# A change to a kernel

A Trainium2 kernel in Tile for eight cores. Each change is traced through the code before it is run; then its result is given, and at the end why.

## The inputs

From the reference program:

~~~python
D_MODEL = 2048
BATCH = 1
SEQ = 256
DEPTH = 1
CHUNK = 64
N_BRANCH = 4
BRANCH_WIDTH = D_MODEL // 2
POOL_WIDTH = BRANCH_WIDTH
POOL_WINDOWS = (2, 4, 8, 16)
POOL_GROUP = POOL_WIDTH // len(POOL_WINDOWS)
SSD_INNER = BRANCH_WIDTH
SSD_HEADDIM = 64
SSD_HEADS = SSD_INNER // SSD_HEADDIM
SSD_STATE = 128
SSD_GROUPS = 4
SSD_HPG = SSD_HEADS // SSD_GROUPS
SSD_CONV = 4
SSD_CONV_DIM = SSD_INNER + 2 * SSD_GROUPS * SSD_STATE
SSD_NORM_GROUPS = SSD_GROUPS
HGRN_KDIM = 128
HGRN_HEADS = BRANCH_WIDTH // HGRN_KDIM
HGRN_VDIM = BRANCH_WIDTH // HGRN_HEADS
HGRN_KEY_WIDTH = HGRN_HEADS * HGRN_KDIM
HGRN_VAL_WIDTH = HGRN_HEADS * HGRN_VDIM
MEM_TOKENS = 256
MEM_HEADS = 4
MEM_WIDTH = BRANCH_WIDTH
MEM_HEAD_DIM = MEM_WIDTH // MEM_HEADS
IN_SPLITS = (POOL_WIDTH, SSD_INNER, SSD_CONV_DIM, SSD_HEADS,
             HGRN_KEY_WIDTH, HGRN_KEY_WIDTH, HGRN_VAL_WIDTH, HGRN_VAL_WIDTH,
             MEM_WIDTH, N_BRANCH * D_MODEL)
IN_COLS = sum(IN_SPLITS)
N_EXPERTS = 64
~~~

The reference program's inputs, by name, type and shape, before any split over the cores:

~~~text
x: bfloat16 [1, 256, 2048]
mem: bfloat16 [1, 256, 2048]
w_in: bfloat16 [1, 2048, 17424]
conv_w: bfloat16 [1, 4, 2048]
conv_b: bfloat16 [1, 2048]
dt_bias: bfloat16 [1, 16]
a_log: bfloat16 [1, 16]
d_skip: bfloat16 [1, 16]
ssd_norm: bfloat16 [1, 1024]
pool_w: bfloat16 [1, 4, 256, 256]
pool_scale: bfloat16 [1, 1024]
hgrn_lb: bfloat16 [1, 1024]
hgrn_norm: bfloat16 [1, 128]
w_mem_kv: bfloat16 [1, 2048, 2048]
w_branch: bfloat16 [1, 4, 1024, 2048]
w_o: bfloat16 [1, 2048, 2048]
ln1_g: bfloat16 [1, 2048]
ln1_b: bfloat16 [1, 2048]
w_router: bfloat16 [1, 2048, 64]
router_bias: bfloat16 [1, 64]
w_exp_gate: bfloat16 [1, 64, 2048, 256]
w_exp_up: bfloat16 [1, 64, 2048, 256]
w_exp_down: bfloat16 [1, 64, 256, 2048]
w_sh_gate: bfloat16 [1, 2048, 256]
w_sh_up: bfloat16 [1, 2048, 256]
w_sh_down: bfloat16 [1, 256, 2048]
ln2_g: bfloat16 [1, 2048]
ln2_b: bfloat16 [1, 2048]
~~~

## The kernel

This version passes the check below. Parts that the changes do not touch are left out, as marked.

~~~python
import numpy as np
import concourse.bass as bass
from concourse import mybir
F32 = mybir.dt.float32
F16 = mybir.dt.float16
BF = mybir.dt.bfloat16
U8 = mybir.dt.uint8
ACT = mybir.ActivationFunctionType
ALU = mybir.AluOpType
AX = mybir.AxisListType
GROUPS = [list(range(8))]
CORES = ("core_a", "core_b", "hbm")
# ... lines 13 to 15 left out
CAP = 64
# ... lines 17 to 31 left out
def _consts(nc):
    c = {}
    eye = np.eye(128, dtype=np.float32)
    c["idb"] = nc.inline_tensor(_bf16(eye), name="c_idb")
    c["idh"] = nc.inline_tensor(eye.astype(np.float16), name="c_idh")
    s = np.arange(128)[:, None]
    t = np.arange(128)[None, :]
    masks = []
    for m in LEVELS[1:]:
        same = (s // (2 * m)) == (t // (2 * m))
# ... lines 42 to 44 left out
    c["masks"] = nc.inline_tensor(mk, name="c_masks")
# ... lines 46 to 53 left out
    c["strict"] = nc.inline_tensor(_bf16(st), name="c_strict")
# ... lines 55 to 62 left out
    c["poolA"] = nc.inline_tensor(A.astype(np.float16), name="c_poolA")
    io = np.broadcast_to(np.arange(CAP, dtype=np.float32)[None, :], (128, CAP)).copy()
    c["iota"] = nc.inline_tensor(io, name="c_iota")
    return c
def kernel(tc, ins, outs):
    nc = tc.nc
    C = _consts(nc)
    pid = nc.partition_id()
    V, S, G, T = nc.vector, nc.scalar, nc.gpsimd, nc.tensor
    out = outs[0][0]
    with tc.manual_schedule(engines={mybir.EngineType.PE}), tc.sbuf_pool(name="cst", bufs=1) as cp, tc.sbuf_pool(name="wts", bufs=12) as wp, \
            tc.sbuf_pool(name="act", bufs=1) as ap, \
            tc.psum_pool(name="pb", bufs=6) as pb, tc.psum_pool(name="pbig", bufs=1) as pbig:
        def bank(dt=F32, cols=512):
            return pb.tile([128, cols], dt, name="bank")
        def wslot():
            return wp.tile([128, 4160], BF, name="w")
        S.preload_act_table_set("natural_log_exp_and_others")
        big = []
        def after(a, b, sync=True):
            tc.add_manual_dep(a.ins, b.ins.name,
                              mybir.DependencyInfo(mybir.DependencyClass.Sync if sync else mybir.DependencyClass.NoSync,
                                                   mybir.DependencyReason.DATA), reason="order")
        def bigload(out_, in_):
            ins_ = nc.sync.dma_start(out=out_, in_=in_)
            if len(big) >= INFLIGHT:
# ... lines 89 to 99 stand in the diff
        xr = ins["x"][0].rearrange("(t p) d -> p t d", p=128)
        for h in range(2):
            bigload(x_sb[:, :, h * 1024:(h + 1) * 1024], xr[:, :, h * 1024:(h + 1) * 1024])
        w_in = ins["w_in"][0]
        wir = w_in.rearrange("(k p) c -> p k c", p=128)
        col0 = pid * 1024 + (pid // 4) * 16
        wA = []
# ... lines 107 to 113 stand in the diff
        head = pid // 2
        wkr = ins["w_mem_kv"][0].rearrange("(k p) c -> p k c", p=128)
        w_k = load3(wkr[:, :, bass.ds(head * 256, 256)], 16)
        n_wv = len(big)
        w_v = load3(wkr[:, :, bass.ds(head * 256 + 1024, 256)], 16)
        w_q = load3(wir[:, :, bass.ds(head * 256 + 8208, 256)], 16)
        n_g0 = len(big)
        w_g = [load3(wir[:, :, bass.ds(pid * 256 + 9232 + n * 2048, 256)], 16) for n in range(4)]
        wr = cp.tile([128, 16, 64], BF, name="wr")
        bigload(wr[:], ins["w_router"][0].rearrange("(k p) c -> p k c", p=128))
        pws = wslot()
        pwt = pws[:, 0:2048].rearrange("p (g j c) -> p g j c", g=4, j=2)
        bigload(pwt.rearrange("p g j c -> p (g j) c"), ins["pool_w"][0].rearrange("g (j p) c -> p (g j) c", p=128))
        wshg = pws[:, 2048:3072].rearrange("p (w k c) -> p w k c", w=2, k=16)
        bigload(wshg[:, 0], ins["w_sh_gate"][0].rearrange("(p k) c -> p k c", p=128))
        bigload(wshg[:, 1], ins["w_sh_up"][0].rearrange("(p k) c -> p k c", p=128))
# ... lines 130 to 148 stand in the diff
        G.dma_start(out=prm[8:24, :], in_=ins["ln1_g"].rearrange("o (r p) -> (o r) p", p=128))
        G.dma_start(out=prm[24:40, :], in_=ins["ln1_b"].rearrange("o (r p) -> (o r) p", p=128))
        G.dma_start(out=prm[40:56, :], in_=ins["ln2_g"].rearrange("o (r p) -> (o r) p", p=128))
        G.dma_start(out=prm[56:72, :], in_=ins["ln2_b"].rearrange("o (r p) -> (o r) p", p=128))
        G.dma_start(out=prm[72:80, :], in_=ins["ssd_norm"].rearrange("o (r p) -> (o r) p", p=128))
        cwr = ins["conv_w"][0]
        G.dma_start(out=prm[80:84, :], in_=cwr[:, bass.ds(pid * 128, 128)])
        G.dma_start(out=prm[84:88, :], in_=cwr[:, bass.ds(pid * 128 + 1024, 128)])
# ... lines 157 to 162 stand in the diff
        dsk = cp.tile([128, 1], BF, name="dsk")
        for h in range(2):
            G.dma_start(out=dsk[h * 64:(h + 1) * 64, :],
                        in_=ins["d_skip"][0, bass.ds(pid * 2 + h, 1)].partition_broadcast(64))
        rb = cp.tile([32, 64], BF, name="rb")
        G.dma_start(out=rb[:], in_=ins["router_bias"][0, :].partition_broadcast(32))
        eps = cp.tile([128, 1], F32, name="eps")
# ... lines 170 to 184 stand in the diff
                for k in range(4):
                    for t in range(2):
                        T.transpose(pv[:, k, t * 128:(t + 1) * 128], src[:, t, (q * 4 + k) * 128:(q * 4 + k + 1) * 128], idb[:])
                if q % 2 == 0:
# ... lines 189 to 202 stand in the diff
                for ct in range(8):
                    T.matmul(accs[ct // 2][:, (ct % 2) * 256:(ct % 2) * 256 + 256], wA[i][:, k, ct * 128:(ct + 1) * 128],
                             xT[:, kt, :], start=False, stop=last, skip_group_check=True)
                for t in range(2):
                    T.matmul(dtp[:, t * 16:(t + 1) * 16], xT[:, kt, t * 128:(t + 1) * 128], wA[i][:, k, 1024:1040],
                             start=False, stop=last, skip_group_check=True)
        for b in range(4):
            o = a_src[:, 2 * b:2 * b + 2, 0:256]
            i_ = accs[b][:].rearrange("p (s c) -> p s c", s=2)
            if b % 2 == 0:
                V.tensor_copy(o, i_)
            else:
                S.copy(o, i_)
        a_done = V.tensor_copy(a_src[:, :, 256:264].bitcast(F32).rearrange("p s (t h) -> p s t h", t=2),
                      dtp[:, 0:32].rearrange("p (t s h) -> p s t h", t=2, h=2))
        with tc.collective(replica_groups=GROUPS, shared_outs=[a_rx[:]], sems=1) as cc:
            n = cc.remote_dma_broadcast_einops(a_rx[:].bitcast(F32), a_src[:].bitcast(F32), remote_sem=cc.sems[0], rearrange="R p S f -> S p R f")
            cc.wait_inc(cc.sems[0], n, acquire=[a_rx[:]])
        after(big[n_wv], a_done)
        U_, Z_, XS_, BC_, Q_, F_, I_, GG_ = [a_rx[:, r, 0:256] for r in range(8)]
        dtr = a_rx[:, 3, 256:264].bitcast(F32).rearrange("p (t h) -> p t h", t=2)
# ... lines 224 to 240 stand in the diff
        dskf = ap.tile([128, 1], F32, name="dskf")
        V.tensor_copy(dskf[:], dsk[:])
        xh = ap.tile([128, 16, 128], BF, name="xh", tag="HW")
        V.tensor_copy(xh[:], xT[:, :, bass.ds((V.partition_id() % 2) * 128, 128)])
        kT = ap.tile([128, 2, 256], F16, name="kT", tag="KT")
        vm = ap.tile([128, 2, 256], F16, name="vm", tag="VM")
        qT = ap.tile([128, 2, 128], F16, name="qT", tag="qT")
        ps = bank()
# ... lines 249 to 251 left out
        S.copy(kT[:].rearrange("p c m -> p (c m)"), ps[:])
        cvb = []
        for j, src in ((1, BC_), (0, XS_)):
            ps = bank()
            for sh in range(4):
                T.matmul(ps[:, sh:256], dg[:, j, 3 - sh, :], src[:, 0:256 - sh], start=sh == 0, stop=sh == 3, skip_group_check=True)
            cvb.append(ps)
        cs = ap.tile([128, 2, 256], F32, name="cs", tag="EM")
        bch = ap.tile([128, 256], F16, name="bch", tag="bch")
        xsh = ap.tile([128, 256], F16, name="xsh")
        def conv_silu(j, dst):
            S.activation(cs[:, j, :], cvb[j][:, 0:256], ACT.Exp, scale=-1.0, bias=ncb[:, 1 - j:2 - j])
            S.activation(cs[:, j, :], cs[:, j, :], ACT.Ln, bias=one[:, 0:1])
# ... lines 265 to 271 stand in the diff
            cc.wait_inc(cc.sems[0], n, acquire=[bca[:]])
        lf = ap.tile([128, 256], F32, name="lf", tag="LF")
        S.activation(lf[:], F_, ACT.Exp, scale=-1.0)
        S.activation(lf[:], lf[:], ACT.Ln, bias=one[:, 0:1])
        kf = ap.tile([128, 256], F32, name="kf", tag="kf")
# ... lines 277 to 282 stand in the diff
        S.activation(sg[:], sg[:], ACT.Exp, scale=-1.0)
        G.tensor_scalar(kf[:], kf[:], -1.0, 1.0, ALU.mult, ALU.add)
        qf = ap.tile([128, 256], F32, name="qf", tag="qf")
        G.tensor_tensor(qf[:], Q_, sg[:, 1, :], ALU.mult)
        ee = ap.tile([128, 6, 256], F32, name="ee", tag="B4")
        for j, m in enumerate(LEVELS):
            nb = 128 // m
            bv = bb[:].rearrange("p (n s m) -> p n s m", s=2, m=m)
            ev = ee[:, j, :].rearrange("p (n s m) -> p n s m", s=2, m=m)
            mid = bv[:, :, 0, m - 1:m].broadcast_to([128, nb, m])
            V.tensor_tensor(ev[:, :, 1, :], mid, bv[:, :, 1, :], ALU.subtract)
            V.tensor_tensor(ev[:, :, 0, :], bv[:, :, 0, :], mid, ALU.subtract)
            if j == 2:
                S.activation(ee[:, 0:3, :], ee[:, 0:3, :], ACT.Exp)
        S.activation(ee[:, 3:6, :], ee[:, 3:6, :], ACT.Exp)
        b4 = ap.tile([128, 256], F32, name="b4", tag="b4t")
        b4v = bb[:].rearrange("p (n m) -> p n m", m=4)
        V.tensor_tensor(b4[:].rearrange("p (n m) -> p n m", m=4), b4v, b4v[:, :, 0:1].broadcast_to([128, 64, 4]), ALU.subtract)
        e4 = ap.tile([128, 2, 256], F32, name="e4", tag="E4")
        S.activation(e4[:, 0, :], b4[:], ACT.Exp, scale=-1.0)
        S.activation(e4[:, 1, :], b4[:], ACT.Exp)
        conv_silu(1, xsh[:])
        zs = ap.tile([128, 256], F32, name="zs", tag="zs")
        G.tensor_tensor(zs[:], Z_, sg[:, 0, :], ALU.mult)
        gs = ap.tile([128, 256], F32, name="gs", tag="gs")
        G.tensor_tensor(gs[:], GG_, sg[:, 2, :], ALU.mult)
        ps = bank(F16, 1024)
        for t in range(2):
            T.transpose(ps[:, t * 128:(t + 1) * 128], U_[:, t * 128:(t + 1) * 128], idh[:])
            T.transpose(ps[:, (2 + t) * 128:(3 + t) * 128], I_[:, t * 128:(t + 1) * 128], idh[:])
        uv = ap.tile([128, 4, 128], F16, name="uv")
        V.tensor_copy(uv[:].rearrange("p c m -> p (c m)"), ps[:, 0:512])
        ps = bank()
        for c in range(2):
            for k in range(16):
                T.matmul(ps[:, c * 256:(c + 1) * 256], mT[:, k, c * 128:(c + 1) * 128], w_v[:, k, :], start=k == 0, stop=k == 15)
        S.copy(vm[:].rearrange("p c m -> p (c m)"), ps[:])
        ps = bank()
# ... lines 321 to 340 stand in the diff
        T.matmul(psc[:, 2:4], U32, ad[:, 1, :], start=False, stop=True)
        nacs = ap.tile([128, 2, 2], F32, name="nacs")
        V.tensor_scalar(nacs[:].rearrange("p t h -> p (t h)"), psc[:, 0:4], -1.0, None, ALU.mult)
        psb = bank()
        for h in range(2):
            o = psb[:, h * 256:(h + 1) * 256]
            T.matmul(o, adb[:, 0, h, :], f32c[:, 0:2, :], start=True, stop=False)
            T.matmul(o[:, 128:256], adb[:, 1, h, :], U32, start=False, stop=True)
        pst = bank(F16, 1024)
        for t in range(2):
            T.transpose(pst[:, t * 128:(t + 1) * 128], xsh[:, t * 128:(t + 1) * 128], idh[:])
        pbv = psb[:].rearrange("p (h t c) -> p h t c", h=2, t=2)
        em = ap.tile([128, 2, 3, 128], F32, name="em", tag="EM")
        V.tensor_tensor(em[:, :, 0, :], pbv[:, :, 0, :], NEG.unsqueeze(1).broadcast_to([128, 2, 128]), ALU.add)
        V.tensor_tensor(em[:, :, 2, :], pbv[:, :, 1, :], NEG.unsqueeze(1).broadcast_to([128, 2, 128]), ALU.add)
        for h in range(2):
            S.activation(em[:, h, 0, :], em[:, h, 0, :], ACT.Exp, bias=nacs[:, 0, h:h + 1])
            S.activation(em[:, h, 1, :], pbv[:, h, 1, :], ACT.Exp, bias=nacs[:, 0, h:h + 1])
            S.activation(em[:, h, 2, :], em[:, h, 2, :], ACT.Exp, bias=nacs[:, 1, h:h + 1])
        xd = ap.tile([128, 2, 128], F16, name="xd")
# ... lines 361 to 364 left out
        ps = bank()
# ... lines 366 to 390 left out
        ps = bank()
# ... lines 392 to 424 left out
        ps = bank(F16, 1024)
# ... lines 426 to 433 left out
        ps = bank()
# ... lines 435 to 439 left out
        yb = ap.tile([128, 8, 2, 256], F16, name="yb", tag="B3")
        def gather(dst, src):
            with tc.collective(replica_groups=GROUPS, shared_outs=[dst[:]], sems=1) as cc:
                n = cc.remote_dma_broadcast_einops(dst[:].rearrange("p r n t -> p r (n t)"), src[:].rearrange("p n t -> p (n t)"),
                                                   remote_sem=cc.sems[0], repeat="R p f -> S p R f")
                cc.wait_inc(cc.sems[0], n, acquire=[dst[:]])
# ... lines 446 to 448 left out
        for h, py in ((0, psy), (1, psy2)):
            o = py[h * 64:(h + 1) * 64, 0:256]
# ... lines 451 to 458 left out
        for h, py in ((0, psy), (1, psy2)):
            r = slice(h * 64, (h + 1) * 64)
            V.scalar_tensor_tensor(ysd[r, :], xsh[r, :], dskf[r, 0:1], py[r, 0:256], ALU.mult, ALU.add)
        gate_mm(1, 1, gp1)
        gate_act(1, gp1)
        po = bank()
# ... lines 465 to 471 stand in the diff
        gp2 = bank()
        gate_mm(2, 0, gp2)
        pm = bank()
        T.matmul(pm[:, 0:256], ONE32, osq[:], start=True, stop=True)
        rs = ap.tile([128, 256], F32, name="rs", tag="b4t")
        S.activation(rs[:], pm[:, 0:256], ACT.Ln, scale=1.0 / 128.0, bias=eps[:, 0:1])
        S.activation(rs[:], rs[:], ACT.Exp, scale=-0.5)
        V.tensor_tensor(y12[:, 1, :], og[:], rs[:], ALU.mult)
        gather(yb, y12)
# ... lines 481 to 486 left out
        xo = ap.tile([128, 16, 2, 16], BF, name="xo", tag="xo")
        vp = V.partition_id()
        for j in range(2):
            V.tensor_copy(xo[:, :, j, :], xT[:, :, bass.ds(vp * 16 + j * 128, 16)])
        yp = ap.tile([128, 8, 256], F16, name="yp", tag="BCA")
# ... lines 492 to 510 left out
        def branch(n, step):
# ... lines 512 to 519 left out
            else:
                tmp = ap.tile([128, 2, 256], F32, name="tmp", tag="E4")
                for d in range(2):
                    V.tensor_tensor(tmp[:, d], pv[:, d], gl[:, 2 * n + d, :], ALU.mult)
                    V.tensor_tensor((mgh if step == 3 else mg)[:, d], mg[:, d], tmp[:, d], ALU.add)
        branch(3, 0)
        branch(0, 1)
        yf = ap.tile([128, 8, 256], F16, name="yf", tag="SG")
        fac = ap.tile([128, 4, 256], F32, name="fac", tag="AS")
        sq32 = ap.tile([128, 8, 256], BF, name="sq32", tag="AR")
        S.activation(sq32[:, 0:4], yb[:, 0:4, 0, :], ACT.Square)
        V.tensor_tensor(sq32[:, 4:8], yb[:, 4:8, 0, :], yb[:, 4:8, 0, :], ALU.mult)
        branch(2, 2)
        for g in range(0, 4, 2):
            ps = bank()
            for gg in range(2):
                for j in range(2):
                    T.matmul(ps[:, gg * 256:(gg + 1) * 256], strict[:, 1, :], sq32[:, 2 * (g + gg) + j, :], start=j == 0, stop=j == 1)
            fv = fac[:, g:g + 2, :].rearrange("p g t -> p (g t)")
# ... lines 539 to 569 stand in the diff
            S.activation(sq[:], pre[:], ACT.Square)
            V.tensor_reduce(st[:, 0:32], pvt, AX.X, ALU.add)
            V.tensor_reduce(st[:, 32:64], sq[:].rearrange("p (d t) -> p t d", d=16), AX.X, ALU.add)
            pl = bank()
            T.matmul(pl[:, 0:64], ONE32, st[:], start=True, stop=True)
            mu = ap.tile([128, 64], F32, name="lnmu")
            V.tensor_scalar(mu[:], pl[:, 0:64], 1.0 / 2048.0, None, ALU.mult)
            m2 = ap.tile([128, 32], F32, name="lnm2")
            V.tensor_tensor(m2[:], mu[:, 0:32], mu[:, 0:32], ALU.mult)
            V.tensor_tensor(mu[:, 32:64], mu[:, 32:64], m2[:], ALU.subtract)
            V.tensor_scalar(mu[:, 32:64], mu[:, 32:64], 0.0, None, ALU.max)
# ... lines 581 to 590 stand in the diff
                T.matmul(ps[:], idh[:], rx[:, r, :], start=r == 0, stop=r == 7)
            return ps
        ps = sum_parts(prx)
# ... lines 594 to 625 stand in the diff
        for g in range(8):
            V.max(g8[:, g, :], ch[:, g * 8:(g + 1) * 8])
        gsc = ap.tile([32, 8], F32, name="gsc")
        V.tensor_tensor(gsc[:], g8[:, :, 0], g8[:, :, 1], ALU.add)
# ... lines 630 to 633 left out
        V.tensor_scalar(gm[:, 1, :], gm[:, 0, :], 1.0, 1e4, ALU.subtract, ALU.mult)
        cm = ap.tile([32, 8, 8], F32, name="cm")
        V.tensor_tensor(cm[:], ch[:].rearrange("p (g e) -> p g e", g=8), gm[:, 0, :].unsqueeze(2).broadcast_to([32, 8, 8]), ALU.mult)
        V.tensor_tensor(cm[:], cm[:], gm[:, 1, :].unsqueeze(2).broadcast_to([32, 8, 8]), ALU.add)
        etop = ap.tile([32, 8], F32, name="etop")
        V.max(etop[:], cm[:].rearrange("p g e -> p (g e)"))
        wt = ap.tile([32, 64], F32, name="wt")
        wsum = ap.tile([32, 2], F32, name="wsum")
# ... lines 642 to 648 stand in the diff
                                               sizes={"j": 2})
            cc.wait_inc(cc.sems[0], n, acquire=[W[:]])
        def glu(ps, nw, dst):
            sgt = ap.tile([128, 2 * nw], F32, name="glus%d" % nw, tag="E4")
            sigm(sgt[:], ps[:, 0:2 * nw])
            V.tensor_tensor(sgt[:], sgt[:], ps[:, 0:2 * nw], ALU.mult)
            V.tensor_tensor(dst, sgt[:], ps[:, 2 * nw:4 * nw], ALU.mult)
        hT = ap.tile([128, 16, 256], BF, name="hT", tag="B2")
        for q in range(4):
            ps = bank(BF, 1024)
            pv = ps[:].rearrange("p (k t) -> p k t", k=4)
            for k in range(4):
                for j in range(2):
                    T.transpose(pv[:, k, j * 128:(j + 1) * 128], H[:, j, q * 4 + k:2048:16], idb[:])
            if q % 2 == 0:
# ... lines 664 to 684 stand in the diff
        V.tensor_scalar(sel[:], wm[:], 0.0, None, ALU.is_gt)
        ps = bank()
        T.matmul(ps[:, 0:8], strict[:, 0, :], sel[:, 0, :], start=True, stop=True)
        T.matmul(ps[:, 8:16], strict[:, 1, :], sel[:, 0, :], start=True, stop=False)
        T.matmul(ps[:, 8:16], strict[:, 0, :], sel[:, 1, :], start=False, stop=True)
        pos = ap.tile([128, 16], F32, name="pos")
        V.tensor_scalar(pos[:], sel[:].rearrange("p j e -> p (j e)"), 1.0, -1e4, ALU.subtract, ALU.mult)
        V.tensor_tensor(pos[:], pos[:], ps[:, 0:16], ALU.add)
        Gt = ap.tile([128, 2, 8, CAP], BF, name="Gt", tag="EM")
        Gw = ap.tile([128, 2, 8, CAP], BF, name="Gw", tag="QK")
        posv = pos[:].rearrange("p (j e) -> p j e", j=2)
        for q in range(4):
            V.tensor_tensor(Gt[:, :, 2 * q:2 * q + 2, :], iota[:].unsqueeze(1).unsqueeze(1).broadcast_to([128, 2, 2, CAP]),
                            posv[:, :, 2 * q:2 * q + 2].unsqueeze(3).broadcast_to([128, 2, 2, CAP]), ALU.is_equal)
        G.tensor_tensor(Gw[:], Gt[:], wm[:].unsqueeze(3).broadcast_to([128, 2, 8, CAP]), ALU.mult)
# ... lines 700 to 711 stand in the diff
                ps = bank()
                for k in range(4):
                    kt = half * 4 + k
                    for j in range(2):
# ... lines 716 to 720 left out
                else:
                    S.copy(o, ps[:])
            xgs[q] = xg
        def gate_up(e):
            ps = bank()
            for wi in range(2):
                for f in range(2):
                    o = ps[:, (wi * 2 + f) * CAP:(wi * 2 + f + 1) * CAP]
                    for k in range(16):
                        T.matmul(o, wes[e][wi][:, k, f * 128:(f + 1) * 128], xgs[e // 2][:, k, (e % 2) * CAP:(e % 2 + 1) * CAP],
                                 start=k == 0, stop=k == 15)
            a = ap.tile([128, 2, CAP], BF, name="aex%d" % (e % 3))
            glu(ps, CAP, a[:].rearrange("p f t -> p (f t)"))
            acts[e] = a
        def down(q):
            for half in range(2):
                py = pbig.tile([128, 2, 512], F32, name="py")
                for c in range(2):
                    for f in range(2):
                        for i in range(2):
                            T.matmul(py[i * CAP:(i + 1) * CAP, c, :], acts[2 * q + i][:, f, :],
                                     wes[2 * q + i][2][:, f, (half * 2 + c) * 512:(half * 2 + c + 1) * 512], start=f == 0, stop=f == 1)
                o = ysb2[q // 2][:, q % 2, half * 1024:(half + 1) * 1024]
                if half == 0:
                    V.tensor_copy(o, py[:].rearrange("p c f -> p (c f)"))
                else:
                    S.copy(o, py[:].rearrange("p c f -> p (c f)"))
        gather_tok(0)
        gate_up(0)
        gather_tok(1)
        gate_up(1)
        gate_up(2)
# ... lines 753 to 763 stand in the diff
        for q in range(4):
            for j in range(2):
# ... lines 766 to 803 stand in the diff
~~~

## The check

Each version is built for the chip and then run in the instruction-level simulator with its race detector on. The run must end, and the outputs must be finite and agree with the reference within bounds. A version can fail by a data race, a semaphore race, a deadlock, NaN or inf, wrong values, a read of memory that it has not written, or a refusal by the build. The simulator fills memory that was never written with NaN and refuses most reads of bytes that still belong to an earlier tile. Tile gives a tile its slot at its first write; tiles of one tag take their slots in the order in which the code first writes them, while other ready work may be reordered; a deadlock over slots is found when the kernel is built.

## Change 1, to the kernel above

~~~diff
--- before.py
+++ after.py
@@ -89,11 +89,18 @@
                 after(ins_, big[-INFLIGHT])
             big.append(ins_)
             return ins_
-        def load3(src, a):
-            w = wslot()
+        def load3(src, a, tag=None):
+            w = wslot() if tag is None else ap.tile([128, 4096], BF, name="wx", tag=tag)
             v = w[:, 0:4096].rearrange("p (a c) -> p a c", a=a)
             bigload(v, src)
             return v
+        zb = cp.tile([128, 128], BF, name="zb")
+        V.memset(zb[:], 0.0)
+        ZR = zb[:].unsqueeze(1).broadcast_to([128, 4, 128])
+        def warm(n):
+            jk = pbig.tile([128, 2, 512], F32, name="py")
+            for i in range(n):
+                T.matmul(jk[:, 0, :], zb[:], ZR, start=True, stop=True)
         idb = cp.tile([128, 128], BF, name="idb")
         nc.scalar.dma_start(out=idb[:], in_=C["idb"][:])
         x_sb = wslot()[:, 0:4096].rearrange("p (t d) -> p t d", t=2)
@@ -107,7 +114,11 @@
         for i in range(4):
             w = wslot()
             wv = w[:].rearrange("p (k c) -> p k c", k=4)
-            bigload(wv, wir[:, i * 4:(i + 1) * 4, bass.ds(col0, 1040)])
+            if i == 0:
+                for hk in range(2):
+                    bigload(wv[:, 2 * hk:2 * hk + 2], wir[:, 2 * hk:2 * hk + 2, bass.ds(col0, 1040)])
+            else:
+                bigload(wv, wir[:, i * 4:(i + 1) * 4, bass.ds(col0, 1040)])
             wA.append(wv)
         m_sb = wslot()[:, 0:4096].rearrange("p (t d) -> p t d", t=2)
         bigload(m_sb, ins["mem"][0].rearrange("(t p) d -> p t d", p=128))
@@ -130,19 +141,13 @@
         wsh = cp.tile([128, 2, 16, 32], BF, name="wsh")
         V.tensor_copy(wsh[:], wshg)
         wbr = ins["w_branch"][0].rearrange("n (k p) c -> p (n k) c", p=128)
+        n_wb = len(big)
         w_b = [load3(wbr[:, 0:16, :], 16), load3(wbr[:, 16:32, :], 16)]
         w_o = load3(ins["w_o"][0].rearrange("(k p) c -> p k c", p=128), 2)
         def cload(name, shape, dt, src):
             t = cp.tile(shape, dt, name=name)
             G.dma_start(out=t[:], in_=src)
             return t
-        idh = cload("idh", [128, 128], F16, C["idh"][:])
-        f32c = cload("f32c", [128, 3, 128], F32, C["f32c"][:])
-        U32, ONE32, NEG = f32c[:, 0, :], f32c[:, 1, :], f32c[:, 2, :]
-        masks = cload("masks", [128, 6, 128], U8, C["masks"][:])
-        strict = cload("strict", [128, 2, 128], BF, C["strict"][:])
-        poolA = cload("poolA", [128, 2, 256], F16, C["poolA"][bass.ds(head, 1)].rearrange("o p t c -> p (o t) c"))
-        iota = cload("iota", [128, CAP], F32, C["iota"][:])
         prm = cp.tile([96, 128], BF, name="prm")
         V.memset(prm[:], 0.0)
         G.dma_start(out=prm[0:8, :], in_=ins["pool_scale"].rearrange("o (r p) -> (o r) p", p=128))
@@ -157,6 +162,13 @@
         G.dma_start(out=prm[88:89, :], in_=ins["conv_b"][:, bass.ds(pid * 128, 128)])
         G.dma_start(out=prm[89:90, :], in_=ins["conv_b"][:, bass.ds(pid * 128 + 1024, 128)])
         G.dma_start(out=prm[90:91, :], in_=ins["hgrn_norm"][:, :])
+        idh = cload("idh", [128, 128], F16, C["idh"][:])
+        f32c = cload("f32c", [128, 3, 128], F32, C["f32c"][:])
+        U32, ONE32, NEG = f32c[:, 0, :], f32c[:, 1, :], f32c[:, 2, :]
+        masks = cload("masks", [128, 6, 128], U8, C["masks"][:])
+        strict = cload("strict", [128, 2, 128], BF, C["strict"][:])
+        poolA = cload("poolA", [128, 2, 256], F16, C["poolA"][bass.ds(head, 1)].rearrange("o p t c -> p (o t) c"))
+        iota = cload("iota", [128, CAP], F32, C["iota"][:])
         hp = cp.tile([128, 3, 2], BF, name="hp")
         G.dma_start(out=hp[:, 0, :], in_=ins["dt_bias"][0, bass.ds(pid * 2, 2)].partition_broadcast(128))
         G.dma_start(out=hp[:, 1, :], in_=ins["a_log"][0, bass.ds(pid * 2, 2)].partition_broadcast(128))
@@ -170,15 +182,13 @@
         V.memset(eps[:], EPS)
         one = cp.tile([128, 1], F32, name="one")
         V.memset(one[:], 1.0)
-        zb = cp.tile([128, 128], BF, name="zb")
-        V.memset(zb[:], 0.0)
         xT = ap.tile([128, 16, 256], BF, name="xT", tag="B0")
         mT = ap.tile([128, 16, 256], BF, name="mT", tag="B1")
         def sigm(dst, src):
             S.activation(dst, src, ACT.Exp, scale=-1.0)
             S.activation(dst, dst, ACT.Ln, bias=one[0:dst.shape[0], 0:1])
             S.activation(dst, dst, ACT.Exp, scale=-1.0)
-        def transpose_in(src, dst):
+        def transpose_in(src, dst, nb=4):
             for q in range(4):
                 ps = bank(BF, 1024)
                 pv = ps[:].rearrange("p (k t) -> p k t", k=4)
@@ -189,14 +199,27 @@
                     V.tensor_copy(dst[:, q * 4:q * 4 + 4, :], pv)
                 else:
                     S.copy(dst[:, q * 4:q * 4 + 4, :], pv)
-        transpose_in(x_sb, xT)
+        accs = [bank() for _ in range(4)]
+        dtpt = pbig.tile([128, 2, 512], F32, name="py")
+        dtp = dtpt[:, 0, :]
+        for b in [x_[:] for x_ in accs] + [dtp]:
+            T.matmul(b, zb[:], ZR, start=True, stop=False, skip_group_check=True)
+        transpose_in(x_sb, xT, 1)
         a_src = ap.tile([128, 8, 264], F16, name="a_src", tag="AS")
         a_rx = ap.tile([128, 8, 264], F16, name="a_rx", tag="AR")
-        accs = [bank() for _ in range(4)]
-        dtp = bank()
-        for b in accs + [dtp]:
-            T.matmul(b[:], zb[:], xT[:, 0:2, :], start=True, stop=False, skip_group_check=True)
         for i in range(4):
+            if i == 3:
+                prp = dtpt[:, 1, :].bitcast(BF)
+                T.transpose(prp[:, 0:96], prm[:], idb[0:96, 0:96])
+                par = cp.tile([128, 96], F32, name="par")
+                V.tensor_copy(par[:], prp[:, 0:96])
+                PSC, L1G, L1B, L2G, L2B, SSN = par[:, 0:8], par[:, 8:24], par[:, 24:40], par[:, 40:56], par[:, 56:72], par[:, 72:80]
+                CWX, CWB, CBX, CBB, HGN = par[:, 80:84], par[:, 84:88], par[:, 88:89], par[:, 89:90], par[:, 90:91]
+                ncb = cp.tile([128, 2], F32, name="ncb")
+                V.tensor_scalar(ncb[:], par[:, 88:90], -1.0, None, ALU.mult)
+                dg = ap.tile([128, 2, 4, 128], BF, name="dg", tag="h1")
+                for j in (4, 5, 6, 7, 0, 1, 2, 3):
+                    V.tensor_scalar(dg[:, j // 4, j % 4, :], idb[:], par[:, 80 + j:81 + j], None, ALU.mult)
             for k in range(4):
                 kt = i * 4 + k
                 last = kt == 15
@@ -224,17 +247,6 @@
         y03 = ap.tile([128, 2, 256], F16, name="y03")
         y12 = ap.tile([128, 2, 256], F16, name="y12")
         transpose_in(m_sb, mT)
-        prp = bank(BF, 1024)
-        T.transpose(prp[:, 0:96], prm[:], idb[0:96, 0:96])
-        par = cp.tile([128, 96], F32, name="par")
-        V.tensor_copy(par[:], prp[:, 0:96])
-        PSC, L1G, L1B, L2G, L2B, SSN = par[:, 0:8], par[:, 8:24], par[:, 24:40], par[:, 40:56], par[:, 56:72], par[:, 72:80]
-        CWX, CWB, CBX, CBB, HGN = par[:, 80:84], par[:, 84:88], par[:, 88:89], par[:, 89:90], par[:, 90:91]
-        ncb = cp.tile([128, 2], F32, name="ncb")
-        V.tensor_scalar(ncb[:], par[:, 88:90], -1.0, None, ALU.mult)
-        dg = ap.tile([128, 2, 4, 128], BF, name="dg", tag="h1")
-        for j in range(8):
-            G.tensor_scalar(dg[:, j // 4, j % 4, :], idb[:], par[:, 80 + j:81 + j], None, ALU.mult)
         hpf = ap.tile([128, 2, 2], F32, name="hpf")
         V.tensor_copy(hpf[:], hp[:, 0:2, :])
         S.activation(hpf[:, 1, :], hpf[:, 1, :], ACT.Exp)
@@ -265,7 +277,7 @@
             S.activation(cs[:, j, :], cs[:, j, :], ACT.Exp, scale=-1.0)
             return V.scalar_tensor_tensor(dst, cvb[j][:, 0:256], par[:, 89 - j:90 - j], cs[:, j, :], ALU.add, ALU.mult)
         bc_done = conv_silu(0, bch[:])
-        after(big[n_g0], bc_done)
+        after(big[n_g0 + 1], bc_done)
         bca = ap.tile([128, 8, 256], F16, name="bca", tag="BCA")
         with tc.collective(replica_groups=GROUPS, shared_outs=[bca[:]], sems=1) as cc:
             n = cc.remote_dma_broadcast_einops(bca[:], bch[:], remote_sem=cc.sems[0], repeat="R p f -> S p R f")
@@ -277,6 +289,20 @@
         S.activation(kf[:], lf[:], ACT.Exp, scale=-1.0)
         bb = ap.tile([128, 256], F32, name="bb")
         V.tensor_tensor_scan(bb[:], one[:, 0:1].broadcast_to([128, 256]), lf[:], 0.0, ALU.mult, ALU.add)
+        dt_ = ap.tile([128, 2, 2], F32, name="dt_")
+        t1 = ap.tile([128, 2, 2], F32, name="t1")
+        t2 = ap.tile([128, 2, 2], F32, name="t2")
+        V.tensor_tensor(dt_[:], dtr, hpf[:, 0:1, :].broadcast_to([128, 2, 2]), ALU.add)
+        S.activation(t1[:], dt_[:], ACT.Abs)
+        S.activation(t1[:], t1[:], ACT.Exp, scale=-1.0)
+        S.activation(t1[:], t1[:], ACT.Ln, bias=one[:, 0:1])
+        V.tensor_scalar(t2[:], dt_[:], 0.0, None, ALU.max)
+        V.tensor_tensor(dt_[:], t1[:], t2[:], ALU.add)
+        ad = ap.tile([128, 2, 2], F32, name="ad")
+        V.scalar_tensor_tensor(ad[:], dt_[:], -1.0, hpf[:, 1:2, :].broadcast_to([128, 2, 2]), ALU.mult, ALU.mult)
+        adb = ap.tile([128, 2, 2, 128], F32, name="adb", tag="ADB")
+        G.tensor_copy(adb[:].rearrange("p t h c -> p (t h) c"),
+                      ad[:].rearrange("p t h -> p (t h)").unsqueeze(2).broadcast_to([128, 4, 128]))
         sg = ap.tile([128, 3, 256], F32, name="sg", tag="SG")
         S.activation(sg[:], a_rx[:, 1:8:3, 0:256], ACT.Exp, scale=-1.0)
         S.activation(sg[:], sg[:], ACT.Ln, bias=one[:, 0:1])
@@ -321,20 +347,6 @@
         T.matmul(ps[:, 0:256], uv[:, 0, :], poolA[:, 0, :], start=True, stop=False)
         T.matmul(ps[:, 128:256], uv[:, 1, :], poolA[:, 1, 128:256], start=False, stop=True)
         S.copy(y03[:, 0, :], ps[:, 0:256])
-        dt_ = ap.tile([128, 2, 2], F32, name="dt_")
-        t1 = ap.tile([128, 2, 2], F32, name="t1")
-        t2 = ap.tile([128, 2, 2], F32, name="t2")
-        V.tensor_tensor(dt_[:], dtr, hpf[:, 0:1, :].broadcast_to([128, 2, 2]), ALU.add)
-        S.activation(t1[:], dt_[:], ACT.Abs)
-        S.activation(t1[:], t1[:], ACT.Exp, scale=-1.0)
-        S.activation(t1[:], t1[:], ACT.Ln, bias=one[:, 0:1])
-        V.tensor_scalar(t2[:], dt_[:], 0.0, None, ALU.max)
-        V.tensor_tensor(dt_[:], t1[:], t2[:], ALU.add)
-        ad = ap.tile([128, 2, 2], F32, name="ad")
-        V.scalar_tensor_tensor(ad[:], dt_[:], -1.0, hpf[:, 1:2, :].broadcast_to([128, 2, 2]), ALU.mult, ALU.mult)
-        adb = ap.tile([128, 2, 2, 128], F32, name="adb", tag="ADB")
-        G.tensor_copy(adb[:].rearrange("p t h c -> p (t h) c"),
-                      ad[:].rearrange("p t h -> p (t h)").unsqueeze(2).broadcast_to([128, 4, 128]))
         psc = bank()
         T.matmul(psc[:, 0:2], U32, ad[:, 0, :], start=True, stop=True)
         T.matmul(psc[:, 2:4], ONE32, ad[:, 0, :], start=True, stop=False)
@@ -465,7 +477,7 @@
         T.matmul(po[:, 0:256], uv[:, 2, :], att[:, 0:2, :], start=True, stop=False)
         T.matmul(po[:, 128:256], uv[:, 3, :], att[:, 2, :], start=False, stop=True)
         osq = ap.tile([128, 256], F32, name="osq", tag="LF")
-        S.activation(osq[:], po[:, 0:256], ACT.Square)
+        pm_done = S.activation(osq[:], po[:, 0:256], ACT.Square)
         V.tensor_tensor(y12[:, 0, :], ysd[:], zs[:], ALU.mult)
         og = ap.tile([128, 256], F32, name="og", tag="PRR")
         V.scalar_tensor_tensor(og[:], po[:, 0:256], HGN, gs[:], ALU.mult, ALU.mult)
@@ -539,31 +551,36 @@
             S.activation(fv, ps[:], ACT.Ln, scale=1.0 / 256.0, bias=eps[:, 0:1])
             S.activation(fv, fv, ACT.Exp, scale=-0.5)
             for r in range(2 * g, 2 * g + 4):
-                V.scalar_tensor_tensor(yf[:, r, :], yb[:, r, 0, :], SSN[:, r:r + 1], fac[:, r // 2, :], ALU.mult, ALU.mult)
+                if r % 4 == 3:
+                    S.activation(yf[:, r, :], yb[:, r, 0, :], ACT.Copy, scale=SSN[:, r:r + 1])
+                    G.tensor_tensor(yf[:, r, :], yf[:, r, :], fac[:, r // 2, :], ALU.mult)
+                else:
+                    V.scalar_tensor_tensor(yf[:, r, :], yb[:, r, 0, :], SSN[:, r:r + 1], fac[:, r // 2, :], ALU.mult, ALU.mult)
         branch(1, 3)
         part = ap.tile([128, 8, 16, 32], F16, name="part", tag="B1")
         prx = ap.tile([128, 8, 512], F16, name="prx", tag="B2")
-        def evac_part(ps, d2, engine_v):
+        def evac_part(ps, d2, engine_v, part):
             for dd in range(2):
                 o = part[:, :, d2 * 2 + dd, :].rearrange("p s (j q) -> p j s q", j=2)
                 i_ = ps[:, dd * 256:(dd + 1) * 256].rearrange("p (j s q) -> p j s q", j=2, s=8)
-                for j in range(2):
-                    if engine_v:
-                        V.tensor_copy(o[:, j], i_[:, j])
-                    else:
-                        S.copy(o[:, j], i_[:, j])
+                if engine_v:
+                    h = V.tensor_copy(o, i_)
+                else:
+                    h = S.copy(o, i_)
+            return h
         for d2 in range(8):
             ps = bank()
             for dd in range(2):
                 dt0 = (d2 * 2 + dd) * 128
                 for k in range(2):
                     T.matmul(ps[:, dd * 256:(dd + 1) * 256], w_o[:, k, dt0:dt0 + 128], mgh[:, k, :], start=k == 0, stop=k == 1)
-            evac_part(ps, d2, d2 % 2 == 0)
+            wo_done = evac_part(ps, d2, d2 % 2 == 0, part)
+        warm(12)
         with tc.collective(replica_groups=GROUPS, shared_outs=[prx[:]], sems=1) as cc:
             n = cc.remote_dma_broadcast_einops(prx[:], part[:].rearrange("p s d t -> p s (d t)"), remote_sem=cc.sems[0],
                                                rearrange="R p S f -> S p R f")
             cc.wait_inc(cc.sems[0], n, acquire=[prx[:]])
-        def layer_norm(pre, dst, gg, bb_):
+        def layer_norm(pre, dst, gg, bb_, half_done=None):
             pvt = pre[:].rearrange("p (d t) -> p t d", d=16)
             sq = ap.tile([128, 512], F32, name="lnsq", tag="E4")
             st = ap.tile([128, 64], F32, name="lnst")
@@ -581,10 +598,19 @@
             S.activation(mu[:, 32:64], mu[:, 32:64], ACT.Ln, bias=eps[:, 0:1])
             S.activation(mu[:, 32:64], mu[:, 32:64], ACT.Exp, scale=-0.5)
             p3 = pre[:].rearrange("p (d t) -> p d t", d=16)
-            V.tensor_tensor(p3, p3, mu[:, 0:32].unsqueeze(1).broadcast_to([128, 16, 32]), ALU.subtract)
-            V.tensor_tensor(p3, p3, mu[:, 32:64].unsqueeze(1).broadcast_to([128, 16, 32]), ALU.mult)
-            V.tensor_tensor(p3, p3, gg.unsqueeze(2).broadcast_to([128, 16, 32]), ALU.mult)
-            V.tensor_tensor(dst, p3, bb_.unsqueeze(2).broadcast_to([128, 16, 32]), ALU.add)
+            mub = mu[:, 0:32].unsqueeze(1)
+            rsb = mu[:, 32:64].unsqueeze(1)
+            for hf in range(2):
+                for eng, a, b in ((V, 0, 6), (G, 6, 8)):
+                    r = slice(hf * 8 + a, hf * 8 + b)
+                    sh = [128, b - a, 32]
+                    pp = p3[:, r, :]
+                    eng.tensor_tensor(pp, pp, mub.broadcast_to(sh), ALU.subtract)
+                    eng.tensor_tensor(pp, pp, rsb.broadcast_to(sh), ALU.mult)
+                    eng.tensor_tensor(pp, pp, gg[:, r].unsqueeze(2).broadcast_to(sh), ALU.mult)
+                    eng.tensor_tensor(dst[:, r, :], pp, bb_[:, r].unsqueeze(2).broadcast_to(sh), ALU.add)
+                if half_done is not None:
+                    half_done(hf)
         def sum_parts(rx):
             ps = bank()
             for r in range(8):
@@ -594,32 +620,34 @@
         pre = ap.tile([128, 512], F32, name="pre", tag="ADB")
         V.scalar_tensor_tensor(pre[:], xo[:].rearrange("p d j q -> p (d j q)"), ALPHA, ps[:], ALU.mult, ALU.add)
         h1 = ap.tile([128, 16, 32], F32, name="h1", tag="h1")
-        layer_norm(pre, h1[:], L1G, L1B)
         hh = ap.tile([128, 16, 32], BF, name="hh", tag="kf")
         hl = ap.tile([128, 16, 32], BF, name="hl", tag="qf")
-        V.tensor_copy(hh[:], h1[:])
-        V.tensor_tensor(hl[:], h1[:], hh[:], ALU.subtract)
         hw = ap.tile([32, 2048], BF, name="hw", tag="HW")
         ww = ap.tile([32, 64], F32, name="ww")
-        for q in range(2):
+        rps = bank()
+        warm(8)
+        hw_done = []
+        def ln1_half(q):
+            r = slice(q * 8, q * 8 + 8)
+            S.copy(hh[:, r, :], h1[:, r, :])
             ps = bank(BF, 1024)
             for k in range(8):
                 T.transpose(ps[0:32, k * 128:(k + 1) * 128], hh[:, q * 8 + k, :], idb[:])
-            if q == 0:
-                V.tensor_copy(hw[:, 0:1024], ps[0:32, :])
-            else:
-                S.copy(hw[:, 1024:2048], ps[0:32, :])
+            for k in range(8):
+                T.matmul(rps[0:32, 0:64], hh[:, q * 8 + k, :], wr[:, q * 8 + k, :], start=(q == 0 and k == 0), stop=False)
+            S.copy(hw[:, q * 1024:q * 1024 + 512], ps[0:32, 0:512])
+            hw_done.append(V.tensor_copy(hw[:, q * 1024 + 512:q * 1024 + 1024], ps[0:32, 512:1024]))
+            V.tensor_tensor(hl[:, r, :], h1[:, r, :], hh[:, r, :], ALU.subtract)
+            for k in range(8):
+                T.matmul(rps[0:32, 0:64], hl[:, q * 8 + k, :], wr[:, q * 8 + k, :], start=False, stop=(q == 1 and k == 7))
+        layer_norm(pre, h1[:], L1G, L1B, ln1_half)
         H = ap.tile([128, 2, 2048], BF, name="H", tag="B0")
         with tc.collective(replica_groups=GROUPS, shared_outs=[H[:]], sems=1) as cc:
             n = cc.remote_dma_broadcast_einops(H[:], hw[:], remote_sem=cc.sems[0], repeat="R (j p) c -> S (R p) j c",
                                                sizes={"j": 2})
             cc.wait_inc(cc.sems[0], n, acquire=[H[:]])
-        ps = bank()
-        for j, src in enumerate((hh, hl)):
-            for k in range(16):
-                T.matmul(ps[0:32, 0:64], src[:, k, :], wr[:, k, :], start=(j == 0 and k == 0), stop=(j == 1 and k == 15))
         sc = ap.tile([32, 64], F32, name="sc")
-        sigm(sc[:], ps[0:32, 0:64])
+        sigm(sc[:], rps[0:32, 0:64])
         ch = ap.tile([32, 64], F32, name="ch")
         V.tensor_tensor(ch[:], sc[:], rb[:], ALU.add)
         g8 = ap.tile([32, 8, 8], F32, name="g8")
@@ -642,7 +670,7 @@
         V.scalar_tensor_tensor(wt[:], cm[:].rearrange("p g e -> p (g e)"), etop[:, 7:8], sc[:], ALU.is_ge, ALU.mult)
         V.tensor_reduce(wsum[:, 0:1], wt[:], AX.X, ALU.add)
         V.reciprocal(wsum[:, 1:2], wsum[:, 0:1])
-        V.tensor_scalar(ww[:], wt[:], wsum[:, 1:2], 2.5, ALU.mult, ALU.mult)
+        ww_done = V.tensor_scalar(ww[:], wt[:], wsum[:, 1:2], 2.5, ALU.mult, ALU.mult)
         W = ap.tile([128, 2, 64], F32, name="W")
         with tc.collective(replica_groups=GROUPS, shared_outs=[W[:]], sems=1) as cc:
             n = cc.remote_dma_broadcast_einops(W[:], ww[:], remote_sem=cc.sems[0], repeat="R (j p) c -> S (R p) j c",
@@ -664,21 +692,6 @@
                 S.copy(hT[:, q * 4:q * 4 + 4, :], pv)
             else:
                 V.tensor_copy(hT[:, q * 4:q * 4 + 4, :], pv)
-        wsd = ap.tile([128, 512], BF, name="wsd", tag="gs")
-        for j in range(4):
-            G.dma_start(out=wsd[32 * j:32 * j + 32, :], in_=ins["w_sh_down"][0][:, j * 512:(j + 1) * 512])
-        psh, psu = bank(), bank()
-        for w, ps in enumerate((psh, psu)):
-            for k in range(16):
-                T.matmul(ps[0:32, 0:256], wsh[:, w, k, :], hT[:, k, :], start=k == 0, stop=k == 15)
-        sgs = ap.tile([32, 256], F32, name="sgs", tag="zs")
-        sigm(sgs[:], psh[0:32, 0:256])
-        V.tensor_tensor(sgs[:], sgs[:], psh[0:32, 0:256], ALU.mult)
-        ash = ap.tile([128, 4, 256], BF, name="ash", tag="ADB")
-        G.memset(ash[:], 0.0)
-        for j in range(4):
-            r = slice(32 * j, 32 * j + 32)
-            V.tensor_tensor(ash[r, j, :], sgs[:], psu[0:32, 0:256], ALU.mult)
         wm = ap.tile([128, 2, 8], F32, name="wm")
         V.tensor_copy(wm[:], W[:, :, bass.ds(vp * 8, 8)])
         sel = ap.tile([128, 2, 8], BF, name="sel")
@@ -700,12 +713,17 @@
         ysb2 = [ap.tile([128, 2, 2048], BF, name="ysb%d" % i, tag="B%d" % (3 + i)) for i in range(2)]
         weg, weu, wed = ins["w_exp_gate"][0], ins["w_exp_up"][0], ins["w_exp_down"][0]
         xgs, wes, acts = {}, {}, {}
+        n_e = len(big)
         for q in range(4):
             for i in range(2):
                 e = 2 * q + i
-                wes[e] = (load3(weg[e].rearrange("(k p) c -> p k c", p=128), 16),
-                          load3(weu[e].rearrange("(k p) c -> p k c", p=128), 16),
+                wes[e] = (load3(weg[e].rearrange("(k p) c -> p k c", p=128), 16, "B1" if e == 4 else None),
+                          load3(weu[e].rearrange("(k p) c -> p k c", p=128), 16, "B4" if e == 4 else None),
                           load3(wed[e].rearrange("(k p) c -> p k c", p=128), 2))
+        after(big[n_wb], pm_done)
+        after(big[n_e + 6], wo_done)
+        after(big[n_e + 9], hw_done[1])
+        after(big[n_e + 10], ww_done)
         def gather_tok(q):
             xg = ap.tile([128, 16, 128], BF, name="xg%d" % (q % 2), tag=("AS", "AR")[q % 2])
             for half in range(4):
@@ -753,11 +771,25 @@
         down(0)
         gather_tok(2)
         gate_up(3)
+        wsd = ap.tile([128, 512], BF, name="wsd", tag="gs")
+        for j in range(4):
+            G.dma_start(out=wsd[32 * j:32 * j + 32, :], in_=ins["w_sh_down"][0][:, j * 512:(j + 1) * 512])
+        psh, psu = bank(), bank()
+        for w, ps in enumerate((psh, psu)):
+            for k in range(16):
+                T.matmul(ps[0:32, 0:256], wsh[:, w, k, :], hT[:, k, :], start=k == 0, stop=k == 15)
+        sgs = ap.tile([32, 256], F32, name="sgs", tag="zs")
+        sigm(sgs[:], psh[0:32, 0:256])
+        V.tensor_tensor(sgs[:], sgs[:], psh[0:32, 0:256], ALU.mult)
+        ash = ap.tile([128, 4, 256], BF, name="ash", tag="ADB")
+        G.memset(ash[:], 0.0)
+        for j in range(4):
+            r = slice(32 * j, 32 * j + 32)
+            V.tensor_tensor(ash[r, j, :], sgs[:], psu[0:32, 0:256], ALU.mult)
         gate_up(4)
         down(1)
         gather_tok(3)
         gate_up(5)
-        gate_up(6)
         down(2)
         GwT = ap.tile([128, 4, 256], BF, name="GwT", tag="PWX")
         ps = bank(BF, 1024)
@@ -766,38 +798,53 @@
                 T.transpose(ps[:, q * 256 + j * 128:q * 256 + (j + 1) * 128],
                             Gw[:, j, 2 * q:2 * q + 2, :].rearrange("p e c -> p (e c)"), idb[:])
         S.copy(GwT[:].rearrange("p q t -> p (q t)"), ps[:])
+        def combine(qs, extra, dst):
+            for d2 in range(8):
+                ps = bank()
+                for dd in range(2):
+                    dt0 = (d2 * 2 + dd) * 128
+                    o = ps[:, dd * 256:(dd + 1) * 256]
+                    for n_, q in enumerate(qs):
+                        T.matmul(o, ysb2[q // 2][:, q % 2, dt0:dt0 + 128], GwT[:, q, :], start=n_ == 0, stop=False)
+                    extra(o, dt0)
+                if dst is None:
+                    evac_part(ps, d2, d2 % 2 == 0, part2)
+                elif d2 % 2 == 0:
+                    V.tensor_copy(dst[:, d2], ps[:])
+                else:
+                    S.copy(dst[:, d2], ps[:])
+        early = ap.tile([128, 8, 512], F16, name="early", tag="B0")
+        combine((0, 1, 2), lambda o, dt0: T.matmul(o, wsd[:, dt0 % 512:dt0 % 512 + 128], ash[:, dt0 // 512, :], start=False, stop=True), early)
+        gate_up(6)
         gate_up(7)
         down(3)
-        for d2 in range(8):
-            ps = bank()
-            for dd in range(2):
-                dt0 = (d2 * 2 + dd) * 128
-                for q in range(4):
-                    T.matmul(ps[:, dd * 256:(dd + 1) * 256], ysb2[q // 2][:, q % 2, dt0:dt0 + 128], GwT[:, q, :], start=q == 0, stop=False)
-                T.matmul(ps[:, dd * 256:(dd + 1) * 256], wsd[:, dt0 % 512:dt0 % 512 + 128], ash[:, dt0 // 512, :], start=False, stop=True)
-            evac_part(ps, d2, d2 % 2 == 0)
+        part2 = ap.tile([128, 8, 16, 32], F16, name="part2", tag="B1")
+        combine((3,), lambda o, dt0: T.matmul(o, idh[:], early[:, dt0 // 256, dt0 % 256 * 2:dt0 % 256 * 2 + 256], start=False, stop=True), None)
+        warm(12)
         prx2 = ap.tile([128, 8, 512], F16, name="prx2", tag="B2")
         with tc.collective(replica_groups=GROUPS, shared_outs=[prx2[:]], sems=1) as cc:
-            n = cc.remote_dma_broadcast_einops(prx2[:], part[:].rearrange("p s d t -> p s (d t)"), remote_sem=cc.sems[0],
+            n = cc.remote_dma_broadcast_einops(prx2[:], part2[:].rearrange("p s d t -> p s (d t)"), remote_sem=cc.sems[0],
                                                rearrange="R p S f -> S p R f")
             cc.wait_inc(cc.sems[0], n, acquire=[prx2[:]])
         ps = sum_parts(prx2)
-        pre2 = ap.tile([128, 512], F32, name="pre", tag="ADB")
+        pre2 = ap.tile([128, 512], F32, name="pre2", tag="EM")
         V.scalar_tensor_tensor(pre2[:], h1[:].rearrange("p d t -> p (d t)"), ALPHA, ps[:], ALU.mult, ALU.add)
         ob = ap.tile([128, 16, 32], BF, name="ob", tag="VM")
-        layer_norm(pre2, ob[:], L2G, L2B)
-        fo = ap.tile([32, 2048], BF, name="fo", tag="HW")
-        for q in range(2):
+        fo = ap.tile([32, 2, 1024], BF, name="fo", tag="HW")
+        fin = ap.tile([128, 2, 2, 1024], BF, name="fin", tag="B0")
+        ov = out.rearrange("(j q) (h c) -> q h j c", j=2, h=2)
+        warm(8)
+        def ln2_half(q):
             ps = bank(BF, 1024)
             for k in range(8):
                 T.transpose(ps[0:32, k * 128:(k + 1) * 128], ob[:, q * 8 + k, :], idb[:])
-            if q == 0:
-                V.tensor_copy(fo[:, 0:1024], ps[0:32, :])
-            else:
-                S.copy(fo[:, 1024:2048], ps[0:32, :])
-        fin = ap.tile([128, 2, 2048], BF, name="fin", tag="B0")
-        with tc.collective(replica_groups=GROUPS, shared_outs=[fin[:]], sems=1) as cc:
-            n = cc.remote_dma_broadcast_einops(fin[:], fo[:], remote_sem=cc.sems[0], repeat="R (j p) c -> S (R p) j c",
-                                               sizes={"j": 2})
-            cc.wait_inc(cc.sems[0], n, acquire=[fin[:]])
-        nc.sync.dma_start(out=out.rearrange("(j q) c -> q j c", j=2), in_=fin[:])
+            S.copy(fo[:, q, 0:512], ps[0:32, 0:512])
+            V.tensor_copy(fo[:, q, 512:1024], ps[0:32, 512:1024])
+        layer_norm(pre2, ob[:], L2G, L2B, ln2_half)
+        with tc.collective(replica_groups=GROUPS, shared_outs=[fin[:]], sems=2) as cc:
+            ns = [cc.remote_dma_broadcast_einops(fin[:, q], fo[:, q], remote_sem=cc.sems[q], repeat="R (j p) c -> S (R p) j c",
+                                                 sizes={"j": 2}) for q in range(2)]
+            for q in range(2):
+                cc.wait_inc(cc.sems[q], ns[q], acquire=[fin[:, q]])
+        for q in range(2):
+            nc.sync.dma_start(out=ov[:, q], in_=fin[:, q])
~~~

### Trace

1. Hunks in order.
 - `load3` gains `tag`; `zb` moves up; `warm` writes pbig `py`.
 - The `wA[0]` load becomes two DMAs.
 - `n_wb` is recorded; constant loads go behind the `prm` loads.
 - `accs` and `dtpt` are zeroed before `transpose_in`, with `dtp` in `py` bank 0; the `prm` transpose goes into `py` bank 1 at i == 3; `dg` moves to V.
 - The w_g gate moves to `n_g0 + 1`; the `dt_`/`ad`/`adb` block moves up; `pm_done` is kept.
 - `yf` for r = 3, 7 uses S then G.
 - `evac_part` copies whole `dd` blocks; `layer_norm` is split by halves and by V/G; the router matmuls go into `rps` by halves.
 - The shared expert moves after `gate_up(3)`; the e = 4 loads take tags B1 and B4; four new `after` edges.
 - `gate_up(6)` moves; `combine`, `early` (B0), `part2` (B1), `pre2` (EM); `fin` is sent in two halves on two semaphores.

2. Does the early zeroing break accumulation? `T.matmul(b, zb[:], ZR, start=True, stop=False, ...)` has 4 x 128 = 512 moving columns, one full bank, and `V.memset(zb[:], 0.0)` supplies both operands. Four `accs` leave 2 of 6 banks to the four transposes of `transpose_in`, each evacuated by V or S. The later matmuls carry `start=False` and add to zero. The extra parameter `nb` changes nothing in the printed lines.

3. `dtpt` spans two banks of 2048 B: `dtp = dtpt[:, 0, :]` and `prp = dtpt[:, 1, :].bitcast(BF)`. Could the transpose at i == 3 wipe the bits of `dtp`? The Trainium skill's PSUM page says that a clear covers only the bank holding the output, so bank 1 is cleared and `dtp` keeps its sums. V reads bank 1 while PE writes bank 0, which is no collision. `par` reads columns 0:96, all written by the transpose. `idb` is loaded at the head; `prm` is memset and then filled by the G loads. `dg` is complete before the convolutions read it.

4. `warm` writes bank 0 of `py` with nobody reading. Its uses follow `dtpt` and come before and after `down`'s `py`, all on PE in program order, with one slot. Each `down` writes partitions 0:64 and 64:128 of both banks before V or S reads, so no warm data is consumed.

5. Do the load edges close a cycle? `after(a, b)` makes a wait for b, as in `after(ins_, big[-INFLIGHT])`.
 - w_b waits for `pm_done`, the Square of `po`. `po` needs `uv`, `att` and PE work before it, which in the printed lines uses w_k, w_v, w_q and gates; all these loads precede `n_wb`. `branch`, the apparent user of w_b, comes later.
 - w_g[1] waits for `bc_done`, which needs a_rx, `dg` and the convolutions; no gate weight.
 - n_e+6 (e2 gate) waits for `wo_done`, n_e+9 (e3 gate) for `hw_done[1]`, n_e+10 (e3 up) for `ww_done`. None of these needs an expert weight. `hw_done` has two entries by then.
 - The split of wA[0] shifts `big`, but every index comes from `len(big)`.

6. Slots of `w`: before the experts 1 + 4 + 1 + 3 + 4 + 1 + 2 + 1 = 17 tiles; the experts add 22. Experts 0 to 3 fill 12 slots. By the end of `gate_up(3)` with `down(0)` done, e0 and e1 have freed 3 each, e2 and e3 2 each: 10 slots. What remains is e4's down plus nine for e5 to e7: 10. No load waits for its own consumer.

7. Tag B1: mT, part, e4 gate, part2; each is 8192 B. The e4 gate load waits for `part` to be sent; `part2` is first written after `gate_up(4)` has read it. Tag B4: `ee`, e4 up, `ysb1`. `ysb1` has its `tile()` call before the load, but its first write is in `down(2)`, after `gate_up(4)`. Would the order of `tile()` calls make a cycle? The slot goes at the first write, so the load comes first. Tag B0: H is last read by `gather_tok(3)`, before `early`; `fin` follows the last read of `early`. Some holders of these tags may be in omitted lines.

8. Other tags: EM has Gt last used in `gather_tok(3)`, then `pre2` of 2048 B under em's 3072 B. In the printed lines ADB goes adb, pre, ash in code order. `hT` (B2) now lives to the shared matmuls, still before `prx2`. The `aex` tags run e = 0,3,6 / 1,4,7 / 2,5: act 3 is consumed by `down(1)` before `gate_up(6)`, act 4 by `down(2)` before `gate_up(7)`.

9. Moved `dt_` block: reads `dtr` (a_rx, already acquired), `hpf` and `one`, all earlier. `dt_`, `ad`, `adb` are written before `psc`. Closed.

10. `yf` r = 3: S writes `yb * SSN` as F16, then G multiplies in place by `fac`. All operands are SBUF, so the ban on PSUM for GpSimd does not bite; the scale is a [128,1] F32 column. The product order differs only by rounding.

11. `evac_part`: o is [128,2,8,16] with steps 16, 512, 1; i_ has 128, 16, 1. These are the same pairs as the two j copies made. The gate construction already uses three free dimensions on V; S with three is not shown elsewhere in the printed lines, but the Trainium skill describes operands as a 4-D layout.

12. `layer_norm`: V takes columns 0:6 and 8:14, G 6:8 and 14:16; together 16. G's operands are pre, mu, par, h1 or ob, all SBUF. Mu is finished first; the raw `pre` is read by Square and the first reduce before the in-place subtract, and Tile tracks that write-after-read.

13. Router: `rps` has one start (q = 0, k = 0), then 31 more matmuls, stop on the last: hh 0-7, hl 0-7, hh 8-15, hl 8-15. Transposes go to another bank, so nothing clears it. The sum has the same 32 terms. S reads `ps[0:32, 0:512]` and V `ps[0:32, 512:1024]`: both in one 2 KiB bank. The PSUM page lists even two readers as a collision; Tile serialises two engines on one bank of one tensor, so the two copies get an order. `ln2_half` is the same.

14. `combine`: `early[:, dt0 // 256, dt0 % 256 * 2 : +256]`. d2 = 0, dd = 1: dt0 = 128, row 0, columns 256:512. d2 = 3, dd = 0: dt0 = 768, row 3, 0:256. d2 = 7, dd = 1: 1920, row 7, 256:512. These match `dst[:, d2]`. q 0 to 2 with the shared term, then q 3 plus identity times `early`: each term once. `down(2)` writes q = 2 before the early pass, and GwT is filled before it. F16 rounding is small. The dd = 1 start clears bits only after dd = 0 is complete.

15. `fin`: fo[:, q] [32,1024] goes to fin[:, q] [128,2,1024]; `ov[:, q]` is [128,2,1024], so halves and tokens agree. Semaphore q counts only half q, with its own wait and acquire before its output DMA. `shared_outs` covers the whole tile for the handshake with peers.

16. No fault found. The riskiest access is the e4 up weight in B4 shared with `ysb1`, closed by `gate_up(4)` preceding `down(2)`; next is the shared bank read of step 13, closed by Tile's bank dependency. The residual doubt is the omitted holders of B1 and B4 and the S copy of step 11. The forecast is a pass.

Verdict before the run: it passes the check (chance of passing: 76 in 100).

### Result

The version passed the check.

## Why change 1 passed

A near version deadlocked:

~~~text
concourse.bass_interp.DeadlockException: Deadlock detected!
Tile wx_1439 (needed by I-1440, InstDMACopy from kernel.py::87) is waiting for a slot of tag 'B1' of pool 'act' (bufs=1); all of that tag's slots are held by part_1121.
If the tiles on a line above must be live at the same time, raise bufs= for their tag or give some of them another tag.
Core 0, ins I-1444, InstDMACopy from kernel.py::87 deadlocked waiting for instruction I-1440, InstDMACopy from kernel.py::87 to complete in instruction I-1444
Core 0, ins I-1446, InstDMACopy from kernel.py::87 deadlocked waiting for instruction I-1444, InstDMACopy from kernel.py::87 to start in instruction I-1446
[cut]
~~~

From that version to this one:

~~~diff
--- before.py
+++ after.py
@@ -560,5 +560,5 @@
         part = ap.tile([128, 8, 16, 32], F16, name="part", tag="B1")
         prx = ap.tile([128, 8, 512], F16, name="prx", tag="B2")
-        def evac_part(ps, d2, engine_v):
+        def evac_part(ps, d2, engine_v, part):
             for dd in range(2):
                 o = part[:, :, d2 * 2 + dd, :].rearrange("p s (j q) -> p j s q", j=2)
@@ -575,5 +575,5 @@
                 for k in range(2):
                     T.matmul(ps[:, dd * 256:(dd + 1) * 256], w_o[:, k, dt0:dt0 + 128], mgh[:, k, :], start=k == 0, stop=k == 1)
-            wo_done = evac_part(ps, d2, d2 % 2 == 0)
+            wo_done = evac_part(ps, d2, d2 % 2 == 0, part)
         warm(12)
         with tc.collective(replica_groups=GROUPS, shared_outs=[prx[:]], sems=1) as cc:
@@ -809,5 +809,5 @@
                     extra(o, dt0)
                 if dst is None:
-                    evac_part(ps, d2, d2 % 2 == 0)
+                    evac_part(ps, d2, d2 % 2 == 0, part2)
                 elif d2 % 2 == 0:
                     V.tensor_copy(dst[:, d2], ps[:])
@@ -819,9 +819,10 @@
         gate_up(7)
         down(3)
+        part2 = ap.tile([128, 8, 16, 32], F16, name="part2", tag="B1")
         combine((3,), lambda o, dt0: T.matmul(o, idh[:], early[:, dt0 // 256, dt0 % 256 * 2:dt0 % 256 * 2 + 256], start=False, stop=True), None)
         warm(12)
         prx2 = ap.tile([128, 8, 512], F16, name="prx2", tag="B2")
         with tc.collective(replica_groups=GROUPS, shared_outs=[prx2[:]], sems=1) as cc:
-            n = cc.remote_dma_broadcast_einops(prx2[:], part[:].rearrange("p s d t -> p s (d t)"), remote_sem=cc.sems[0],
+            n = cc.remote_dma_broadcast_einops(prx2[:], part2[:].rearrange("p s d t -> p s (d t)"), remote_sem=cc.sems[0],
                                                rearrange="R p S f -> S p R f")
             cc.wait_inc(cc.sems[0], n, acquire=[prx2[:]])
~~~

Tag `B1` lives in pool `act` with `bufs=1`, and the change sends the e4 gate weight there: `load3(weg[e]..., 16, "B1" if e == 4 else None)`. The tag already belongs to `part`. With `bufs=1` the tag has one slot, which serves one live tile at a time, so `part` must be finished before the load's DMA can write.

The line that keeps this is `part2 = ap.tile([128, 8, 16, 32], F16, name="part2", tag="B1")`, together with `evac_part(ps, d2, d2 % 2 == 0, part2)` and the send from `part2[:]`. With them the last access to `part` is the send to `prx`. The slot then passes from `part` to the e4 weight, which `gate_up(4)` reads, and afterwards to `part2`, first written in the last `combine`.

In the near version `evac_part` closed over the single `part`, the final combine wrote it again, and the `prx2` collective sent it again. So `part` stayed live past `gate_up(4)`. The message states it: `wx_1439` waits for tag `B1`, "held by part_1121". The final `part` writes need `down(3)` and `early`, PE work placed after `gate_up(4)`, which needs that weight. The load queue stalls too: I-1444 waits for I-1440, and I-1446 for I-1444.

The trace in hindsight. The forecast was right. Step 7 decided it: `part` is free once sent, and `part2` is first written after `gate_up(4)`.

Step 6 says "1 + 4 + 1 + 3 + 4 + 1 + 2 + 1 = 17 tiles"; the terms are correct and sum to 17, and "the experts add 22" is the 24 expert loads less the two tagged ones, a subtraction that the step leaves unsaid. Step 3's "no collision" holds because the banks differ.

Steps 7 and 11 left doubts on unseen holders of `B1` and `B4` and on the S copy's shape; the pass settles both for the build and the simulator. A chip run: not run.

To carry over. When a load is given a tag that has one slot, check every later write or read of that tag's earlier tile, including those inside a helper that closes over it: none may need the load's consumer, or, where `tc.manual_schedule` fixes PE's order, PE work placed after it.
